# A change to a kernel

A Trainium2 kernel in raw Bass. Each change is traced through the code before it is run; then its result is given, and at the end why.

## The inputs

From the reference program:

~~~python
D_MODEL = 1024
BATCH = 1
SEQ = 512
DEPTH = 2
DEC_BATCH = 8
DEC_SEQ = 4
PAST_LEN = 512
PAGE_SIZE = 128
N_A_LAYERS = DEPTH // 2
N_B_LAYERS = DEPTH - N_A_LAYERS
D_FF = -(-8 * D_MODEL // (3 * 256)) * 256
CHUNK = 128
D_A = 2 * D_MODEL
A_GROUPS = 8
HEAD_DIM = 64
N_HEADS = D_MODEL // HEAD_DIM
N_KV_HEADS = 4
Q_PER_KV = N_HEADS // N_KV_HEADS
ROPE_DIM = HEAD_DIM // 4
ROPE_THETA = 500000.0
CMP_STRIDE = 16
CMP_LEN = 2 * CMP_STRIDE
SEL_BLOCK = 64
SEL_TOPK = 16
WINDOW = 512
Q_BLOCK = 128
N_BRANCH = 3
EPS = 1e-6
ATTN_SCALE = HEAD_DIM ** -0.5
kernel_name = 'yoco_gmlp_nsa_decode_step'
~~~

The reference program's inputs, by name, type and shape:

~~~text
x_prompt: float32 [1, 512, 1024]
x_sample: float32 [8, 4, 1024]
cache_kv_cmp: float32 [40, 128, 2, 4, 64]
cache_kv_slc: float32 [40, 128, 2, 4, 64]
state_kv_win: float32 [8, 512, 2, 4, 64]
page_table: int32 [8, 4]
norm_mix: float32 [2, 1024]
norm_ffn: float32 [2, 1024]
ffn_w_gate: float32 [2, 1024, 2816]
ffn_w_up: float32 [2, 1024, 2816]
ffn_w_down: float32 [2, 2816, 1024]
a_w_in: float32 [1, 1024, 4096]
a_ln_g: float32 [1, 2048]
a_ln_b: float32 [1, 2048]
a_w_spatial: float32 [1, 8, 128, 128]
a_b_spatial: float32 [1, 8, 128]
a_w_out: float32 [1, 2048, 1024]
kv_norm: float32 [1024]
kv_w: float32 [1024, 1536]
k_norm_cmp: float32 [64]
k_norm_slc: float32 [64]
k_norm_win: float32 [64]
cmp_pos_k: float32 [32, 64]
cmp_pos_v: float32 [32, 64]
cmp_w_k: float32 [32, 64, 64]
cmp_w_v: float32 [32, 64, 64]
b_w_in: float32 [1, 1024, 1072]
b_q_norm: float32 [1, 64]
b_w_out: float32 [1, 1024, 1024]
~~~

## The kernel

This version passes the check below. Parts that the changes do not touch are left out, as marked.

~~~python
import numpy as np
from contextlib import ExitStack
import concourse.bass as bass
from concourse import mybir
F32 = mybir.dt.float32
F32R = mybir.dt.float32r
I32 = mybir.dt.int32
ALU = mybir.AluOpType
ACT = mybir.ActivationFunctionType
AX = mybir.AxisListType
P = 128
D = 1024
KT = D // P
TP, NB, TS = 512, 8, 4
TD = NB * TS
T = TP + TD
HALF = T // 2
TT = TP // P + 1
PAD = TT * P - T
FF = 2816
DA = 2048
GA = 8
NH, NG, R, HD = 16, 4, 4, 64
NBR = 3
PAST, PAGE = 512, 128
PAGES = PAST // PAGE
NPOOL = 40
SUB, NCMP = 16, 31
NSEQ = 1 + NB
EPS = 1e-6
SCALE = HD ** -0.5
NEG = -1e30
FLOOR = -1e29
CW = 256
QT = TP // P
TILE_B = T * 4
ACTB = KT * TILE_B + PAD * 4
A_BASE = 1152
A_RAW = A_BASE
A_WH = A_RAW + 2 * KT * CW * 4
A_WL = A_WH + 2 * KT * CW * 4
A_HT = A_WL + 2 * KT * CW * 4
A_P0 = A_HT + KT * TILE_B
A_P1 = A_P0 + 2 * ACTB
A_P2 = A_P1 + 2 * ACTB
A_V = A_P2 + 2 * KT * TILE_B
A_SG = A_V + TT * DA * 4
A_C = A_SG + 2 * TILE_B
C_ID, C_ONE, C_KEPT = 0, 128, 256
C_TRIL, C_BD, C_REP, C_EARLY = 0, 128, 160, 192
C_BONE, C_CAUS, C_CMP = 0, 128, 256
# ... lines 52 to 54 left out
C_SEL = C_ROPE + TT * 16
C_HM = C_SEL + (NB // 2) * P
C_LATE = C_HM + NH
# ... lines 58 to 60 left out
    late = np.zeros((P, C_LATE), np.float32)
# ... lines 62 to 72 left out
    for qt in range(QT):
# ... lines 74 to 77 left out
    row = np.arange(P)
# ... lines 79 to 94 left out
        self.eng, self.sem, self.n, self.turn = eng, sem, 0, 0
    def put(self, ins):
        ins.then_inc(self.sem, 1)
        self.n += 1
    def settle(self):
        self.eng.wait_ge(self.sem, self.turn + self.n)
# ... lines 101 to 104 left out
        self.turn, self.at = i * per, self.n + per
# ... lines 106 to 112 left out
        self.unit = 0
        self.use = 0
        self.up = 0
    def take(self, items, units, up=0):
        at = (self.item, self.unit, self.use, self.up)
# ... lines 118 to 122 left out
def build_program(nc, x_prompt, x_sample, cache_kv_cmp, cache_kv_slc, state_kv_win, page_table,
# ... lines 124 to 131 left out
    def at(name, addr, shape, dt=F32):
        return nc.alloc_sbuf_tensor_at(name, shape, dt, offset=addr)
    def sem(name):
        return ctx.enter_context(nc.semaphore(name))
# ... lines 136 to 148 left out
    small = at("small", A_C + 1504, [P, 2, 16])
# ... lines 150 to 152 left out
    C_MS, C_RS, C_NIL = 48, 56, 64
    A_X = A_C + 1824
# ... lines 155 to 157 left out
    late = at("late", A_X, [P, C_LATE])
    hgain = at("hgain", A_X + C_LATE * 4, [P, 3, HD])
    gates = at("gates", A_X + C_LATE * 4 + 768, [P, TT, 3 * NH])
# ... lines 161 to 168 left out
    kvtok = at("kvtok", A_P2, [P, TT, NBR * 512])
    qTn = at("qTn", A_P2 + 30720, [P, KT, T])
    qTr = at("qTr", A_P2 + 30720 + KT * TILE_B, [P, KT, T])
    KTb = at("KTb", A_P2 + 30720 + 2 * KT * TILE_B, [P, 2, 2, PAST])
    knT = at("knT", A_P2 + 38912 + 2 * KT * TILE_B, [P, 2, 2, TD])
    assert A_P2 + 38912 + 2 * KT * TILE_B + 512 <= A_SG
    qtok = at("qtok", A_P0, [P, TT, D])
    gw = at("gw", A_P0 + 20480, [P, KT, 3 * NH])
    ksqt = at("ksqt", A_P0 + 22528, [P, TT, 512])
    qsqt = [at(f"qsqt{j}", A_V + 13312 + 5120 * j, [P, TT, CW]) for j in range(2)]
    gwh = at("gwh", A_V + 24576, [P, KT, 3 * NH], F32R)
    gwl = at("gwl", A_V + 26112, [P, KT, 3 * NH], F32R)
    gT = at("gT", A_V + 27648, [3 * NH, T])
    rt = at("rt", A_P0 + 32768, [P, 4, TT * NG * 8])
    assert 32768 + 16 * TT * NG * 8 <= 2 * ACTB
    W2 = at("W2", A_WH, [P, 2, SUB, HD])
    posr = at("posr", A_SG, [SUB, 2, P])
    posT = at("posT", A_SG + 1024, [P, 2, SUB])
    cbuf = [at(f"cbuf{j}", A_WH + 8192 + 8192 * j, [P, PAGES, 512]) for j in range(2)]
    T2 = at("T2", A_P1, [P, 2, NG, PAST])
    vc = at("vc", A_P0 + 20480, [NCMP, NSEQ, 256])
# ... lines 190 to 206 stand in the diff
    KTd = [KTb, at("KTd1", A_P2, [P, 2, 2, PAST])]
    gtmp = at("gtmp", A_SG + 2048, [P, NB // 2, NH, 3])
    PS = ctx.enter_context(nc.psum_tensor("PS", [P, 8, 512], F32))
    ident = cst[:, C_ID:C_ID + P]
    ones = cst[:, C_ONE:C_ONE + P]
# ... lines 212 to 229 left out
    s_out = sem("outputs_stored")
    tok_done = sem("token_major_stored")
    gate_mm, gate_done = sem("gate_products"), sem("gates_done")
    gw_hi, gw_lo, gate_st, gate_tr = sem("gate_weights_high"), sem("gate_weights_split"), sem("gates_stored"), sem("gates_turned")
    k_sq, k_ms, k_sd, k_done = sem("head_squares"), sem("head_means"), sem("head_deviations"), sem("heads_ready")
    t_done, t_evd, t_eva = sem("qk_transposed"), sem("qk_stored_dve"), sem("qk_stored_act")
    c_load = [sem("cmp_cache0"), sem("cmp_cache1")]
    c_tr, c_lo, c_up, c_mm, c_st = sem("cmp_transposed"), sem("cmp_lower"), sem("cmp_upper"), sem("cmp_products"), sem("cmp_stored")
# ... lines 238 to 244 stand in the diff
    kv_load = [sem(f"sample_cache{j}") for j in range(6)]
    d_tr, d_kd, d_ka = sem("sample_keys_transposed"), sem("sample_keys_dve"), sem("sample_keys_act")
    d_s, d_mx, d_ex, d_p = sem("sample_scores"), sem("sample_maxima"), sem("sample_exp"), sem("sample_probs")
    d_pt, d_ptd, d_pta, d_o, d_oe, d_ot, d_oh = (
        sem("sample_probsT"), sem("sample_probsT_dve"), sem("sample_probsT_act"), sem("sample_out"),
# ... lines 250 to 263 left out
    at_ffn = [take_ffn()]
    at_kv = plan.take(6, 6)
    at_q = plan.take(4, 4)
    at_wo = plan.take(4, 4)
# ... lines 268 to 276 stand in the diff
    def pair_of(c):
        return (act1, act2)[c % 2]
    def psum_u(ps, mt):
        return PS[:, 4 * ps + 2 * mt:4 * ps + 2 * mt + 2, 0:HALF]
    def cols(x, c, n=1):
        return x[:, bass.ds(c, n), :] if not isinstance(c, int) else x[:, c:c + n, :]
    block = ctx.enter_context(nc.Block())
    @block.sync
    def _(sp):
# ... lines 286 to 294 left out
        def segment(at, w, turns, c0=0, r0=0, kn=KT, w_b=None):
            item = at[0]
            with sp.Fori(0, turns) as i:
                for s in range(2):
                    if w_b is None:
                        c = sp.snap(c0 + (2 * i + s) * CW)
                        src = block_of(w, r0, kn, c)
                    else:
                        c = sp.snap(c0 + i * CW)
                        src = block_of((w, w_b)[s], r0, kn, c)
# ... lines 305 to 315 left out
        sp.dma_start(xtok[0:TD, QT, :], x_sample.rearrange("b t d -> (b t) d")).then_inc(s_x[QT], 16)
        segment(at_v, a_w_in[0], 4, c0=DA)
        for j, g in enumerate((a_ln_g, a_ln_b)):
            sp.dma_start(ln_gb[:, j, :], g.to_broadcast([P, DA])).then_inc(s_ln, 16)
# ... lines 320 to 328 left out
        sp.dma_start(a_v_sample[0].rearrange("b t d -> (b t) d"), vt[0:TD, QT, :]).then_inc(s_out, 16)
# ... lines 330 to 332 left out
        sp.dma_start(late[:, :], c_late).then_inc(s_late, 16)
        for j, g in enumerate((b_q_norm[0], k_norm_slc, k_norm_win)):
            sp.dma_start(hgain[:, j, :], g.rearrange("(o d) -> o d", o=1).to_broadcast([P, HD])).then_inc(s_late, 16)
        for g2 in range(2):
            sp.dma_start(knc[64 * g2:64 * g2 + 64, :], k_norm_cmp.rearrange("(d o) -> d o", o=1)).then_inc(s_late, 16)
# ... lines 338 to 341 left out
        sp.dma_start(gw[:, :, :], b_w_in[0][:, D:D + 3 * NH].rearrange("(k p) n -> p k n", p=P)).then_inc(s_gw, 16)
# ... lines 343 to 346 left out
        for dst, dst_s, br in ((kv_cmp_prompt, kv_cmp_sample, 0), (kv_slc_prompt, kv_slc_sample, 1),
                               (kv_win_prompt, None, 2)):
            sp.dma_start(dst[0].rearrange("(t p) a g d -> p t (a g d)", p=P),
                         kvtok[:, 0:QT, 512 * br:512 * br + 512]).then_inc(s_out, 16)
            if dst_s is not None:
                sp.dma_start(dst_s.rearrange("b t a g d -> (b t) (a g d)"),
                             kvtok[0:TD, QT, 512 * br:512 * br + 512]).then_inc(s_out, 16)
        for b in range(NB):
            sp.dma_start(kv_win_sample[b, PAST - TS:PAST].rearrange("t a g d -> t (a g d)"),
                         kvtok[TS * b:TS * b + TS, QT, 1024:1536]).then_inc(s_out, 16)
        sp.wait_ge(halves, 2 * (at_q[1] + 4))
        for j, w in enumerate((cmp_w_k, cmp_w_v)):
# ... lines 359 to 361 left out
        def pages(dst, src, b, sem_):
            for pg in range(PAGES):
                v = sp.value_load(ptab[0:1, b * PAGES + pg:b * PAGES + pg + 1], min_val=0, max_val=NPOOL - 1)
                row = src.rearrange("n s a g d -> (n s) (a g d)")[bass.ds(v * PAGE, PAGE), :]
                sp.dma_start(dst[:, pg, :], row).then_inc(sem_, 16)
        sp.wait_ge(s_ptab, 16)
        for b in range(NB):
            if b >= 2:
                sp.wait_ge(c_tr, 4 * b)
            pages(cbuf[b % 2], cache_kv_cmp, b, c_load[b % 2])
        def sample(b):
            j = b % len(slots)
# ... lines 374 to 384 stand in the diff
        sp.wait_ge(d_o, 1)
        for b in range(6, NB):
            sample(b)
        sp.wait_ge(d_o, 2)
        with sp.Fori(0, 2) as i:
            for s in range(2):
# ... lines 391 to 393 left out
                v = b_w_out[0][:, bass.ds(c, CW)].rearrange("(p g r d) n -> p g d r n", p=2, g=2, r=R)
                for g2 in range(2):
                    for p in range(2):
                        sp.dma_start(raw[64 * g2:64 * g2 + 64, s, R * p:R * p + R, :], v[p, g2]).then_inc(loaded[s], 16)
        ffn(1)
        for t in range(TT):
            m = P if t < QT else TD
            sp.wait_ge(y_evd, t + 1)
            sp.wait_ge(y_eva, t + 1)
            dst = y_prompt[0, t * P:(t + 1) * P, :] if t < QT else y_sample.rearrange("b t d -> (b t) d")
            sp.dma_start(dst, ytok[t % 2][0:m, :]).then_inc(y_st[t % 2], 16)
        sp.wait_ge(y_st[0], 48)
        sp.wait_ge(y_st[1], 32)
        sp.wait_ge(s_out, OUTS)
    @block.tensor
    def _(pe):
        def item_a(rs, ps, n, use, X, kn=KT, fresh=None):
            xh, xl = X
            def products(mt, k):
                for W, Xp, last in ((wh, xh, False), (wh, xl, False), (wl, xh, True)):
                    for h in range(2):
                        mm = pe.matmul(PS[:, 4 * ps + 2 * mt + h, 0:HALF], W[:, rs, k, mt * P:mt * P + P],
                                       Xp[:, k * T + h * HALF:k * T + h * HALF + HALF],
                                       start=(k == 0 and W is wh and Xp is xh), stop=(k == kn - 1 and last))
                if k == kn - 1:
                    mm.then_inc(halves, 1)
# ... lines 420 to 431 left out
        def item_b(rs, ps, n, use, X, kn=KT, fresh=None):
            xh, xl = X
            def products(t, k):
                a = k * T + t * P
                for Xp, W in ((xh, wh), (xh, wl), (xl, wh)):
                    mm = pe.matmul(PS[:, 4 * ps + t // 2, t % 2 * CW:t % 2 * CW + CW], Xp[:, a:a + P], W[:, rs, k, :],
# ... lines 438 to 440 left out
            if fresh is None:
                for t in range(TT):
                    if t in (0, QT):
                        pe.wait_ge(free[ps], 2 * use + (t == QT) + 1)
                    for k in range(KT):
                        mm = products(t, k)
                    if t in (QT - 1, QT):
                        mm.then_inc(halves, 1)
            else:
# ... lines 450 to 454 left out
                for t in range(1, TT, 2):
                    for k in range(KT):
                        mm = products(t, k)
                mm.then_inc(halves, 2)
        def segment(item, at, turns, X, kn=KT, fresh=None):
# ... lines 460 to 569 left out
        for br in range(2):
# ... lines 571 to 577 left out
        bank = t_bank(n)
        for br in range(2):
# ... lines 580 to 586 left out
        for t in range(TT):
            m = P if t < QT else TD
            tr = pe.transpose(PS[0:m, 0, t * 48:t * 48 + 48], gT[:, t * P:t * P + m], ident[0:3 * NH, 0:3 * NH])
        tr.then_inc(gate_tr, 1)
        def turn_queries(t, p, bank):
            m = P if t < QT else TD
            for r in range(R):
                tr = pe.transpose(PS[:, bank, r * P:r * P + m], qtok[0:m, t, (R * p + r) * P:(R * p + r + 1) * P],
# ... lines 595 to 598 left out
        for bp in range(NB // 2):
            mm = pe.matmul(PS[:, 5, 48 * bp:48 * bp + 48], late[0:TD, C_SEL + bp * P:C_SEL + (bp + 1) * P],
# ... lines 601 to 603 left out
        for j in range(2):
            tr = pe.transpose(PS[:, 0, j * SUB:j * SUB + SUB], posr[:, j, :], ident[0:SUB, 0:SUB])
# ... lines 606 to 610 left out
        for j in range(2):
            for g2 in range(2):
                for l in range(SUB):
                    mm = pe.matmul(PS[64 * g2:64 * g2 + 64, 0, j:j + 1], W2[:, j, l, :], posT[:, j, l:l + 1],
# ... lines 615 to 623 left out
        def cmp_finish(q):
            pe.wait_ge(n_sq, q + 1)
            if q >= 1:
                pe.wait_ge(n_ms, q)
                pe.wait_ge(vc_done, q)
# ... lines 629 to 631 left out
            for p in range(2):
                tr = pe.transpose(PS[0:NCMP, 7, P + p * P:2 * P + p * P], vcr[:, q, p, :], ident)
            tr.then_inc(vc_tr, 1)
        def cmp_turn(x):
# ... lines 636 to 638 left out
            for p in range(2):
# ... lines 640 to 643 left out
                for pg in range(PAGES):
                    c0 = 256 * j + P * p
                    rows = kvtok[:, pg, c0:c0 + P] if q == 0 else cbuf[(q - 1) % 2][:, pg, c0:c0 + P]
                    tr = pe.transpose(PS[:, m % 4, pg * P:pg * P + P], rows, ident)
                tr.then_inc(c_tr, 1)
        def cmp_mix(x):
# ... lines 650 to 654 left out
            for l in range(SUB):
                for g2 in range(2):
                    rows = T2[:, j, g2:NG:2, l:l + SUB * (NCMP - 1) + 1:SUB]
                    mm = pe.matmul(PS[64 * g2:64 * g2 + 64, 4 + x % 2, 0:2 * NCMP], W2[:, j, l, :], rows,
                                   start=(l == 0), stop=(l == SUB - 1))
            mm.then_inc(c_mm, 1)
        pe.wait_ge(c_fin, 1)
        cmp_turn(0)
        for x in range(2 * NSEQ):
            if x + 1 < 2 * NSEQ:
                cmp_turn(x + 1)
            if x == 1:
                pe.wait_ge(g_d, 1)
            if x >= 2 and x % 2 == 0:
                cmp_finish(x // 2 - 1)
            if 4 <= x < 4 + TQ:
# ... lines 671 to 726 stand in the diff
            C = slots[b % len(slots)]
            pe.wait_ge(kv_load[b % len(slots)], 16 * (PAGES + 1) * (b // len(slots) + 1))
            for br in range(2):
                for p in range(2):
                    if b >= 1:
                        pe.wait_ge((d_kd, d_ka)[p], 2 * (b - 1) + br + 1)
                    for pg in range(PAGES):
                        tr = pe.transpose(PS[:, 2 * br + p, pg * P:pg * P + P], C[:, br, pg, P * p:P * p + P], ident)
                    tr.then_inc(d_tr, 1)
        def d_scores(b):
            bp, s = b // 2, b % 2
            rows = slice(64 * s, 64 * s + 64)
            if bp >= 1 and s == 0:
                pe.wait_ge(d_ex, 5 * bp)
            for br in range(2):
                pe.wait_ge(d_kd, 2 * b + br + 1)
                pe.wait_ge(d_ka, 2 * b + br + 1)
                for p in range(2):
                    pe.matmul(PS[rows, 4 + br, :], Qbd[:, 1, p, b, :], KTd[s][:, br, p, :], start=(p == 0), stop=(p == 1))
# ... lines 746 to 748 left out
            for p in range(2):
                mm = pe.matmul(PS[rows, 6, 2 * TD:2 * TD + NCMP], Qbd[:, 0, p, b, :], kcr[:, 1 + b, p, :],
                               start=(p == 0), stop=(p == 1))
            mm.then_inc(d_s, 1)
        def d_turn(bp):
            pe.wait_ge(d_p, 3 * bp + 3)
            for br in range(2):
                for pg in range(PAGES):
                    c0 = br * (PAST + TD) + pg * P
                    pe.transpose(PS[:, br, pg * P:pg * P + P], PD[:, c0:c0 + P], ident)
            for br in range(2):
                c0 = br * (PAST + TD) + PAST
                pe.transpose(PS[0:TD, 2, br * P:br * P + P], PD[:, c0:c0 + TD], ident)
            c0 = 2 * (PAST + TD)
            pe.transpose(PS[0:NCMP, 2, 2 * P:3 * P], PD[:, c0:c0 + NCMP], ident).then_inc(d_pt, 1)
        def d_weigh(bp):
# ... lines 765 to 768 left out
            for s in range(2):
                C = slots[(2 * bp + s) % len(slots)]
                rows = slice(64 * s, 64 * s + 64)
                out = PS[rows, 7, 0:256]
                for br in range(2):
# ... lines 774 to 776 left out
                    c0 = 512 * (1 + br) + 256
                    pe.matmul(out, PTn[:, br, rows], kvtok[0:TD, QT, c0:c0 + 256], start=False, stop=False)
                mm = pe.matmul(out, PTn[0:NCMP, 2, rows], vc[:, 1 + 2 * bp + s, :], start=False, stop=True)
            mm.then_inc(d_o, 1)
        def d_back(bp):
            pe.wait_ge(d_oe, bp + 1)
            for p in range(2):
                tr = pe.transpose(PS[:, 7, 256 + P * p:256 + P * p + P], od[:, P * p:P * p + P], ident)
# ... lines 785 to 791 stand in the diff
        d_keys(3)
        for bp in range(NB // 2):
            if bp + 1 < NB // 2:
                d_scores(2 * bp + 2)
# ... lines 796 to 798 left out
            if 2 * bp + 4 < NB:
                d_keys(2 * bp + 4)
            d_back(bp)
            if 2 * bp + 4 < NB:
# ... lines 803 to 808 left out
        for t in range(TT):
            m = P if t < QT else TD
            for half in range(2):
                bank = 2 * (t % 4) + half
                if t >= 4:
                    pe.wait_ge((y_evd, y_eva)[half], t - 3)
                for j in range(4):
                    tr = pe.transpose(PS[0:m, bank, j * P:j * P + P], hT[:, 4 * half + j, t * P:t * P + m], ident)
                tr.then_inc(y_tr, 1)
    def turned(n):
        bank = 1 + n % 4 if n < TK + TQ else 6
# ... lines 820 to 845 left out
    def _(act):
        def split(rs, n, turn, unit=None):
# ... lines 848 to 851 left out
        def segment(at, turns, evac, tail=True):
            item, unit, use, up = at
# ... lines 854 to 928 left out
        def normalise(c):
            for t in range(TT):
                v = vt[:, t, 512 * c:512 * c + 512]
                act.activation(v, v, ACT.Identity, bias=stats[:, 40 + t:41 + t],
                               scale=stats[:, 32 + t:33 + t]).then_inc(v_norm, 1)
        normalise(0)
        for c in range(2):
            item, unit, use, up = at_mix[c]
# ... lines 937 to 965 left out
        for br in range(2):
            c0 = 512 * (1 + br)
# ... lines 968 to 972 left out
        for q in range(NG):
# ... lines 974 to 980 left out
            act.activation(qsqt[s][:, :, :].rearrange("p t (r d) -> p t r d", d=HD), query(q), ACT.Square).then_inc(k_sq, 1)
# ... lines 982 to 984 left out
        for h in range(2):
            act.wait_ge(gate_mm, h + 1)
            act.activation(gT[:, h * HALF:h * HALF + HALF], PS[0:3 * NH, 5 * h, 0:HALF], ACT.Copy).then_inc(gate_st, 1)
        def take(n):
            act.wait_ge(t_done, n + 1)
            dst, src = turned(n)
            act.activation(dst, src, ACT.Copy).then_inc(t_eva, 1)
# ... lines 992 to 999 left out
        def lower(x):
            for m in (2 * x, 2 * x + 1):
                act.wait_ge(c_tr, m + 1)
                two = T2[:, x % 2, 2 * (m % 2), :]
                act.activation(two[0:64, :], PS[0:64, m % 4, :], ACT.Copy).then_inc(c_lo, 1)
                act.activation(two[64:P, 0:PAST - SUB], PS[0:64, m % 4, SUB:PAST], ACT.Copy).then_inc(c_lo, 1)
        def cmp_finish(q):
            act.wait_ge(n_ms, q + 1)
            act.activation(krs[:, q, :, :], krs[:, q, :, :], ACT.Sqrt).then_inc(c_sq, 1)
            act.wait_ge(vc_tr, q + 1)
            act.activation(vc[:, q, :], PS[0:NCMP, 7, P:3 * P], ACT.Copy).then_inc(vc_done, 1)
        lower(0)
        for x in range(2 * NSEQ):
            if x + 1 < 2 * NSEQ:
                lower(x + 1)
            if x >= 2 and x % 2 == 0:
                cmp_finish(x // 2 - 1)
# ... lines 1017 to 1052 stand in the diff
            for br in range(2):
                act.wait_ge(d_tr, 4 * b + 2 * br + 2)
                act.activation(KTd[b % 2][:, br, 1, :], PS[:, 2 * br + 1, :], ACT.Copy).then_inc(d_ka, 1)
        def d_exps(bp):
            act.wait_ge(d_mx, bp + 1)
            W = PAST + TD
            for j, (c0, n, src, row) in enumerate(((0, PAST, PS[:, 4, :], 1), (W, PAST, PS[:, 5, :], 2),
                                                   (PAST, TD, PS[:, 6, 0:TD], 1), (W + PAST, TD, PS[:, 6, TD:2 * TD], 2),
                                                   (2 * W, NCMP, PS[:, 6, 2 * TD:2 * TD + NCMP], 0))):
                act.activation(PD[:, c0:c0 + n], src, ACT.Exp, bias=small[:, 0, 3 + row:4 + row], scale=SCALE,
                               accum_out=small[:, 0, 6 + j:7 + j]).then_inc(d_ex, 1)
# ... lines 1064 to 1068 left out
        for bp in range(NB // 2):
            act.wait_ge(d_pt, bp + 1)
            act.activation(PTd[:, 4:8, :].rearrange("p k t -> p (k t)"), PS[:, 1, :], ACT.Copy).then_inc(d_pta, 1)
# ... lines 1072 to 1074 left out
            act.activation(od[:, :], PS[:, 7, 0:256], ACT.Copy).then_inc(d_oe, 1)
# ... lines 1076 to 1078 left out
            for p in range(2):
                for g2 in range(2):
                    act.activation(head_out(oT, p, g2, bp), head_psum(p, g2), ACT.Copy).then_inc(d_oh, 1)
            if 2 * bp + 4 < NB:
                d_keys(2 * bp + 5)
        act.wait_ge(d_oh, 4 * (NB // 2))
        split(0, at_wo[0], at_wo[0] // 2)
        for k in range(KT):
            act.activation(act0[0][:, k * T:(k + 1) * T], oT[:, k, :], ACT.Copy).then_inc(o_hi, 1)
# ... lines 1088 to 1099 left out
    def _(dve):
        link = Link(dve, dstep)
# ... lines 1102 to 1105 left out
        def segment(at, turns, evac, tail=True, steps=0):
            item, unit, use, up = at
# ... lines 1108 to 1294 left out
        for br in range(2):
# ... lines 1296 to 1299 left out
        for br in range(2):
            heads(key(br), 20 * br, 1 + br)
        for br in range(2):
# ... lines 1303 to 1348 left out
        def cmp_mean(q):
            dve.wait_ge(n_sum, q + 1)
            dve.wait_ge(vc_tr, q + 1)
            dve.tensor_scalar(krs[:, q, :, :].rearrange("p a n -> p (a n)"), PS[:, 7, 0:2 * NCMP], 1.0 / HD, EPS,
                              ALU.mult, ALU.add).then_inc(n_ms, 1)
        def cmp_norm(q):
# ... lines 1355 to 1357 left out
            dve.scalar_tensor_tensor(out=k, in0=k, scalar=knc[:, :], in1=r, op0=ALU.mult, op1=ALU.mult).then_inc(n_done, 1)
        def sample_queries(kind):
            q = (qTn, qTr)[kind]
            for p in range(2):
                for g2 in range(2):
                    g = 2 * p + g2
                    dst = Qbd[64 * g2:64 * g2 + 64, kind, p, :, 16 * g:16 * g + 16].rearrange("q b (r t) -> q b r t", r=R)
                    src = q[64 * g2:64 * g2 + 64, R * p:R * p + R, TP:T].rearrange("q r (b t) -> q b r t", b=NB)
                    dve.tensor_copy(dst, src).then_inc(q_bd, 1)
        upper(0)
        for x in range(2 * NSEQ):
# ... lines 1369 to 1373 left out
            if 1 <= x <= 2 * TT and x % 2 == 1:
                dve.wait_ge(t_done, TK + 2 * t + 2)
                rope_products(rows(t), NH, t, 0)
            elif 1 <= x <= 2 * TT:
                link.settle()
                rope_sums(rows(t), NH, t, 0)
                link.settle()
                dve.memset(small[:, 1, 2:3], 0.0).then_inc(k_done, 1)
            dve.wait_ge(c_mm, x + 1)
            q = x // 2
            dst = (kcr, vcr)[x % 2][:, q, :, :].rearrange("p a n -> p (a n)")
            dve.tensor_scalar(dst, PS[:, 4 + x % 2, 0:2 * NCMP], cbias[:, x % 2:x % 2 + 1], None, ALU.add).then_inc(c_st, 1)
            if x % 2 == 0:
                dve.wait_ge(c_st, x + 1)
                dve.tensor_tensor(ksq[:, q, :, :], kcr[:, q, :, :], kcr[:, q, :, :], ALU.mult).then_inc(n_sq, 1)
                if x >= 2:
                    cmp_norm(q - 1)
            if x == 4 + TQ:
                link(dve.memset(Qbd[:, :, :, :, :], 0.0))
                sample_queries(0)
            if x == 5 + TQ:
                dve.wait_ge(t_evd, (TK + TQ + 1) // 2)
                dve.wait_ge(t_eva, (TK + TQ) // 2 + TQ)
# ... lines 1397 to 1439 stand in the diff
                dve.wait_ge(s_out, OUTS)
            for br in range(2):
                dve.wait_ge(d_tr, 4 * b + 2 * br + 1)
                dve.tensor_copy(KTd[b % 2][:, br, 0, :], PS[:, 2 * br, :]).then_inc(d_kd, 1)
        def d_maxima(bp):
            dve.wait_ge(d_s, 2 * bp + 2)
            w = PS[:, 5, 0:TS]
            link.put(dve.tensor_tensor(w, w, late[:, C_WIN:C_WIN + TS], ALU.add))
            v = PS[:, 6, 0:2 * TD].rearrange("p (b t) -> p b t", b=2)
            link(dve.tensor_tensor(v, v, late[:, C_NEW + bp * TD:C_NEW + (bp + 1) * TD].unsqueeze(1).to_broadcast([P, 2, TD]), ALU.add))
            link.put(dve.tensor_reduce(small[:, 1, 2:4], v, AX.X, ALU.max))
            link.put(dve.tensor_reduce(small[:, 0, 0:1], PS[:, 6, 2 * TD:2 * TD + NCMP], AX.X, ALU.max))
            link(dve.tensor_reduce(small[:, 1, 0:2], PS[:, 4:6, :], AX.X, ALU.max))
            link(dve.tensor_tensor(small[:, 0, 1:3], small[:, 1, 0:2], small[:, 1, 2:4], ALU.max))
            dve.tensor_scalar(small[:, 0, 3:6], small[:, 0, 0:3], FLOOR, -SCALE, ALU.max, ALU.mult).then_inc(d_mx, 1)
        def d_scale(bp):
            dve.wait_ge(d_ex, 5 * bp + 5)
            f = small[:, 1, 4:7]
# ... lines 1458 to 1462 left out
            for j, (c0, n) in enumerate(((2 * W, NCMP), (0, W), (W, W))):
                v = PD[:, c0:c0 + n]
                dve.tensor_scalar(v, v, small[:, 1, 4 + j:5 + j], None, ALU.mult).then_inc(d_p, 1)
# ... lines 1466 to 1470 left out
        for bp in range(NB // 2):
# ... lines 1472 to 1475 left out
            dve.tensor_copy(PTn[0:NCMP, 2, :], PS[0:NCMP, 2, 2 * P:3 * P]).then_inc(d_ptd, 1)
            if bp + 1 < NB // 2:
                d_maxima(bp + 1)
            if 2 * bp + 4 < NB:
# ... lines 1480 to 1482 left out
        for k in range(KT):
            dve.wait_ge(o_hi, k + 1)
            dve.tensor_tensor(act0[1][:, k * T:(k + 1) * T], oT[:, k, :], act0[0][:, k * T:(k + 1) * T].bitcast(F32),
                              ALU.subtract).then_inc(o_lo, 1)
# ... lines 1487 to 1489 left out
        ffn(1)
        for t in range(TT):
            m = P if t < QT else TD
            dve.wait_ge(y_tr, 2 * t + 1)
# ... lines 1494 to 1499 stand in the diff
          'kv_norm', 'kv_w', 'k_norm_cmp', 'k_norm_slc', 'k_norm_win', 'cmp_pos_k', 'cmp_pos_v', 'cmp_w_k', 'cmp_w_v',
          'b_w_in', 'b_q_norm', 'b_w_out']
OUTPUTS = [("y_prompt", (1, TP, D)), ("y_sample", (NB, TS, D)),
           ("kv_cmp_prompt", (1, TP, 2, NG, HD)), ("kv_cmp_sample", (NB, TS, 2, NG, HD)),
           ("kv_slc_prompt", (1, TP, 2, NG, HD)), ("kv_slc_sample", (NB, TS, 2, NG, HD)),
           ("kv_win_prompt", (1, TP, 2, NG, HD)), ("kv_win_sample", (NB, PAST, 2, NG, HD)),
           ("a_v_sample", (1, NB, TS, DA))]
# ... lines 1507 to 1521 left out
~~~

## The check

Each version is built for the chip and then run in the instruction-level simulator with its race detector on. The run must end, and the outputs must be finite and agree with the reference within bounds. A version can fail by a data race, a semaphore race, a deadlock, NaN or inf, wrong values, a read of memory that it has not written, or a refusal by the build. The simulator fills memory that was never written with NaN and refuses most reads of bytes that still belong to an earlier tile.

## Change 1, to the kernel above

~~~diff
--- before.py
+++ after.py
@@ -190,17 +190,21 @@
     kcr = at("kcr", A_P0 + 29696, [P, NSEQ, 2, NCMP])
     vcr = at("vcr", A_P1 + 16384, [P, NSEQ, 2, NCMP])
     ksq = at("ksq", A_P1 + 18688, [P, NSEQ, 2, NCMP])
-    krs = at("krs", A_P1 + 20992, [P, NSEQ, 2, NCMP])
+    krs = at("krs", A_WH + 24576, [P, NSEQ, 2, NCMP])
     oT = at("oT", A_P1, [P, KT, T])
-    PTs = at("PTs", A_P1 + KT * TILE_B, [P, 2, PAST])
-    PTc = at("PTc", A_P1 + KT * TILE_B + 4096, [NCMP, P])
-    Qbd = at("Qbd", A_P1 + 23552, [P, 2, 2, NB, 64])
-    PB = [at(f"PB{j}", A_P0 + 4224 * j, [P, 2 * PAST + 32]) for j in range(3)]
+    Qbd = at("Qbd", A_P1 + 21504, [P, 2, 2, NB, 64])
+    PB = at("PB", A_P0, [P, 4, 2, PAST])
+    ecmp = at("ecmp", A_P0 + 8192, [P, 4, NH, 32])
+    vcz = at("vcz", A_P0 + 16384, [P, NG, R, HD])
+    PTs = [at(f"PTs{j}", a, [P, 2, PAST]) for j, a in enumerate((A_SG, A_P1 + 17408, A_P1 + 29696))]
+    PTc = kvtok[:, 0:QT, 0:NG * P]
+    hst = at("hst", A_P1 + 33792, [P, 4, 8])
+    cstat = at("cstat", A_P1 + 33920, [P, 2, 4, NH])
     PD = at("PD", A_P0, [P, 2 * (PAST + TD) + 32])
     PTd = at("PTd", A_P0 + 4608, [P, 8, P])
     PTn = at("PTn", A_P0 + 8704, [TD, 3, P])
     od = at("od", A_P0 + 10240, [P, 256])
-    assert 3 * 4224 <= 20480 and A_P0 + 29696 + 2232 <= A_P1 and 23552 + 8192 <= 2 * ACTB
+    assert A_P0 + 29696 + 2232 <= A_P1 and 34432 <= 2 * ACTB
     slots = [at(f"cache{j}", a, [P, 2, PAGES, 512])
              for j, a in enumerate((A_WH, A_WL, A_RAW, A_P2 + 30720, A_P2 + 30720 + 16384, A_P2 + 8192))]
     ytok = [at(f"ytok{j}", A_P1 + 4096 * j, [P, D]) for j in range(2)]
@@ -238,7 +242,10 @@
     c_ss, c_sd, c_fin = sem("cmp_position_products"), sem("cmp_positions_turned"), sem("cmp_bias_ready")
     n_sq, n_sum, n_ms, n_done = sem("cmp_squares"), sem("cmp_square_sums"), sem("cmp_mean_squares"), sem("cmp_keys_ready")
     vc_tr, vc_done = sem("cmp_values_transposed"), sem("cmp_values_ready")
-    a_s, a_mx, a_ex, a_p = sem("scores_done"), sem("row_maxima"), sem("exponentials"), sem("probs_scaled")
+    a_s, a_mx, a_ex, a_f, a_p = sem("scores_done"), sem("row_maxima"), sem("exponentials"), sem("inverse_sums"), sem("probs_scaled")
+    z_set, z_fill, b_s, b_sh, b_ex, b_p, b_pt, b_pe = (
+        sem("block_buffers_zeroed"), sem("block_values_placed"), sem("block_scores"), sem("block_scores_shifted"),
+        sem("block_exponentials"), sem("block_probs"), sem("block_probs_transposed"), sem("block_probsT_stored"))
     a_pt, a_ptd, a_pta, a_o, a_oh = (sem("probs_transposed"), sem("probsT_dve"), sem("probsT_act"),
                                      sem("heads_out"), sem("heads_stored"))
     q_bd, g_sel, g_d = sem("sample_queries"), sem("sample_gate_rows"), sem("sample_gates")
@@ -268,9 +275,14 @@
     at_ffn.append(take_ffn())
     ITEMS = plan.item
     BEFORE_NORM = [at_mixd[1], at_ffn[0]["down", 2], at_wo]
-    UNITS = QT * NH
-    def unit_of(u):
-        return u // NH, u % NH
+    PAIRS = QT * NH // 2
+    HALVES = 2 * PAIRS
+    def pair(u):
+        return u // (NH // 2), u % (NH // 2) // R, u % R
+    def block_column(qt, p, r):
+        return qt % 2 * 2 * R + p * R + r
+    def head(p, g2, r):
+        return (2 * p + g2) * R + r
     TK, TQ = 5, 2 * TT
     T_END = TK + 2 * TQ
     OUTS = 16 * (NB + 1 + 5 + NB)
@@ -374,11 +386,11 @@
             pages(slots[j][:, 0], cache_kv_slc, b, kv_load[j])
             sp.dma_start(slots[j][:, 1],
                          state_kv_win[b].rearrange("(g p) a h d -> p g (a h d)", p=PAGE)).then_inc(kv_load[j], 16)
-        sp.wait_ge(c_mm, 2 * NSEQ)
+        sp.wait_ge(n_done, NSEQ)
         sp.wait_ge(w_ready, at_wo[0] + 2)
         for b in range(3):
             sample(b)
-        sp.wait_ge(a_o, UNITS)
+        sp.wait_ge(a_o, HALVES)
         sp.wait_ge(s_out, OUTS)
         for b in range(3, 6):
             sample(b)
@@ -671,56 +683,79 @@
                 turn_roped(x - 4)
             cmp_mix(x)
         cmp_finish(NSEQ - 1)
-        def unit(u):
-            qt, h = unit_of(u)
-            g, r = h // R, h % R
-            return qt, g, r, g // 2, g % 2
-        def scores(u):
-            qt, g, r, p, g2 = unit(u)
-            lo, hi = 64 * g2, 64 * g2 + 64
-            q_cols = slice(qt * P, qt * P + P)
-            if u >= 2:
-                pe.wait_ge(a_ex, 3 * (u - 1))
-            for br in range(2):
-                pe.matmul(PS[:, 2 * (u % 2) + br, 0:(qt + 1) * P], qTr[lo:hi, R * p + r, q_cols],
-                          KTb[lo:hi, br, p, 0:(qt + 1) * P], start=True, stop=True)
-            if u >= 1:
-                pe.wait_ge(a_ex, 3 * (u - 1) + 1)
-            pe.matmul(PS[:, 4, 0:NCMP], qTn[lo:hi, R * p + r, q_cols], kcr[lo:hi, 0, p, :],
-                      start=True, stop=True).then_inc(a_s, 1)
-        def turn_probs(u):
-            qt, g, r, p, g2 = unit(u)
-            pe.wait_ge(a_p, 3 * u + 3)
-            for br in range(2):
+        def block_scores():
+            for qt in range(QT):
+                for p in range(2):
+                    for r in range(R):
+                        for g2 in range(2):
+                            lo, hi = 64 * g2, 64 * g2 + 64
+                            bank, c0 = 4 + 2 * (qt // 2) + g2, 32 * block_column(qt, p, r)
+                            mm = pe.matmul(PS[:, bank, c0:c0 + NCMP], qTn[lo:hi, R * p + r, qt * P:qt * P + P],
+                                           kcr[lo:hi, 0, p, :], start=True, stop=True)
+            mm.then_inc(b_s, 1)
+        def block_turn():
+            pe.wait_ge(b_p, 1)
+            for qt in range(QT):
+                for g in range(NG):
+                    c = block_column(qt, g // 2, 0)
+                    tr = pe.transpose(PS[:, 4 + qt, g * P:g * P + P],
+                                      ecmp[:, 2 * (qt // 2) + g % 2, c:c + R, :].rearrange("p r n -> p (r n)"), ident)
+                tr.then_inc(b_pt, 1)
+        def scores(v):
+            (qt, p, r), br = pair(v // 2), v % 2
+            if v >= 2:
+                pe.wait_ge(a_ex, 2 * (v - 1))
+            for g2 in range(2):
+                lo, hi = 64 * g2, 64 * g2 + 64
+                mm = pe.matmul(PS[:, 2 * br + g2, 0:(qt + 1) * P], qTr[lo:hi, R * p + r, qt * P:qt * P + P],
+                               KTb[lo:hi, br, p, 0:(qt + 1) * P], start=True, stop=True)
+            mm.then_inc(a_s, 1)
+        def turn_probs(v):
+            qt = pair(v // 2)[0]
+            pe.wait_ge(a_p, 2 * v + 2)
+            for g2 in range(2):
+                e = 2 * v + g2
+                if e >= 3:
+                    pe.wait_ge((a_pta, a_ptd)[(e - 3) % 2], (e - 3) // 2 + 1)
+                else:
+                    pe.wait_ge(b_pe, QT)
                 for kt in range(qt + 1):
-                    pe.transpose(PS[:, 5 + br, kt * P:kt * P + P], PB[u % 3][:, br * PAST + kt * P:br * PAST + kt * P + P], ident)
-            if u == 0:
-                pe.wait_ge(n_ms, NSEQ)
-                pe.wait_ge(vc_done, NSEQ)
-            if u >= 1:
+                    tr = pe.transpose(PS[:, 5 + e % 3, kt * P:kt * P + P], PB[:, v % 4, g2, kt * P:kt * P + P], ident)
+                tr.then_inc(a_pt, 1)
+        def weigh(v):
+            u, br = v // 2, v % 2
+            qt, p, r = pair(u)
+            pe.wait_ge(a_pta, v + 1)
+            pe.wait_ge(a_ptd, v + 1)
+            if br == 0 and u >= 1:
                 pe.wait_ge(a_oh, u)
-            pe.transpose(PS[0:NCMP, 7, 0:P], PB[u % 3][:, 2 * PAST:2 * PAST + NCMP], ident).then_inc(a_pt, 1)
-        def weigh(u):
-            qt, g, r, p, g2 = unit(u)
-            out = PS[64 * g2:64 * g2 + 64, 7, P:2 * P]
-            pe.wait_ge(a_ptd, 2 * u + 2)
-            pe.wait_ge(a_pta, u + 1)
-            for br in range(2):
-                for kt in range(qt + 1):
-                    c0 = 512 * (1 + br) + 256 + HD * g
-                    pe.matmul(out, kvtok[:, kt, c0:c0 + HD], PTs[:, br, kt * P:kt * P + P],
-                              start=(br == 0 and kt == 0), stop=False)
-            pe.matmul(out, vc[:, 0, HD * g:HD * g + HD], PTc[:, :], start=False, stop=True).then_inc(a_o, 1)
+            for kt in range(qt + 1):
+                for g2 in range(2):
+                    c0 = 512 * (1 + br) + 256 + HD * (2 * p + g2)
+                    mm = pe.matmul(PS[64 * g2:64 * g2 + 64, 4, 0:P], kvtok[:, kt, c0:c0 + HD],
+                                   PTs[v % 3][:, g2, kt * P:kt * P + P], start=(br == 0 and kt == 0), stop=False)
+            if br == 1:
+                for g2 in range(2):
+                    g = 2 * p + g2
+                    mm = pe.matmul(PS[64 * g2:64 * g2 + 64, 4, 0:P], vcz[:, g, r, :], PTc[:, qt, g * P:g * P + P],
+                                   start=False, stop=True)
+            mm.then_inc(a_o, 1)
         pe.wait_ge(t_evd, (TK + TQ + 1) // 2)
         pe.wait_ge(t_eva, (TK + TQ) // 2 + TQ)
         pe.wait_ge(n_done, 1)
-        for i in range(UNITS + 3):
-            if i < UNITS:
+        pe.wait_ge(n_ms, NSEQ)
+        pe.wait_ge(vc_done, NSEQ)
+        block_scores()
+        for i in range(HALVES + 5):
+            if i < HALVES:
                 scores(i)
-            if i >= 3:
-                weigh(i - 3)
-            if 2 <= i < UNITS + 2:
-                turn_probs(i - 2)
+            if i == 2:
+                block_turn()
+                pe.wait_ge(z_fill, R)
+            if i >= 5:
+                weigh(i - 5)
+            if 3 <= i < HALVES + 3:
+                turn_probs(i - 3)
         pe.wait_ge(q_bd, 8)
         pe.wait_ge(n_done, NSEQ)
         def d_keys(b):
@@ -785,7 +820,7 @@
             tr.then_inc(d_ot, 1)
         d_keys(0)
         d_keys(1)
-        pe.wait_ge(a_oh, UNITS)
+        pe.wait_ge(a_oh, PAIRS)
         d_scores(0)
         d_scores(1)
         d_keys(2)
@@ -1017,36 +1052,44 @@
             if 4 <= x < 4 + TQ:
                 take(TK + TQ + x - 4)
         cmp_finish(NSEQ - 1)
-        def exps(u):
-            qt, par = unit_of(u)[0], u % 2
-            row = PB[u % 3]
+        act.wait_ge(z_set, 2)
+        for r in range(R):
+            act.activation(vcz[32 * r:32 * r + NCMP, :, r, :], vc[:, 0, :].rearrange("n (g d) -> n g d", g=NG),
+                           ACT.Copy).then_inc(z_fill, 1)
+        def exps(v):
+            qt, br = pair(v // 2)[0], v % 2
             W = (qt + 1) * P
-            act.wait_ge(a_mx, u + 1)
-            if u >= 3:
-                act.wait_ge(a_pt, u - 2)
-            for j, (dst, src) in enumerate(((row[:, 2 * PAST:2 * PAST + NCMP], PS[:, 4, 0:NCMP]),
-                                            (row[:, 0:W], PS[:, 2 * par, 0:W]),
-                                            (row[:, PAST:PAST + W], PS[:, 2 * par + 1, 0:W]))):
-                act.activation(dst, src, ACT.Exp, bias=small[:, par, 3 + j:4 + j], scale=SCALE,
-                               accum_out=small[:, par, 6 + j:7 + j]).then_inc(a_ex, 1)
+            act.wait_ge(a_mx, v + 1)
+            if v >= 4:
+                act.wait_ge(a_pt, 2 * v - 6)
+            for g2 in range(2):
+                act.activation(PB[:, v % 4, g2, 0:W], PS[:, 2 * br + g2, 0:W], ACT.Exp, bias=hst[:, v % 4, 2 + g2:3 + g2],
+                               scale=SCALE, accum_out=hst[:, v % 4, 4 + g2:5 + g2]).then_inc(a_ex, 1)
         def heads_out(u):
-            qt, h = unit_of(u)
-            g, r = h // R, h % R
-            lo = 64 * (g % 2)
-            act.wait_ge(a_o, u + 1)
-            act.activation(oT[lo:lo + 64, R * (g // 2) + r, qt * P:qt * P + P], PS[lo:lo + 64, 7, P:2 * P],
-                           ACT.Copy).then_inc(a_oh, 1)
-        def probs_turned(u):
-            W = (unit_of(u)[0] + 1) * P
-            act.wait_ge(a_pt, u + 1)
-            act.activation(PTs[:, 0, 0:W], PS[:, 5, 0:W], ACT.Copy).then_inc(a_pta, 1)
-        for i in range(UNITS + 3):
-            if i >= 3:
-                heads_out(i - 3)
-            if i < UNITS:
+            qt, p, r = pair(u)
+            act.wait_ge(a_o, 2 * u + 2)
+            act.activation(oT[:, R * p + r, qt * P:qt * P + P], PS[:, 4, 0:P], ACT.Copy).then_inc(a_oh, 1)
+        def probs_turned(v):
+            u = v // 2
+            W = (pair(u)[0] + 1) * P
+            act.wait_ge(a_pt, 2 * v + 1)
+            if v >= 3:
+                act.wait_ge(a_o, v - 2)
+            act.activation(PTs[v % 3][:, 0, 0:W], PS[:, 5 + 2 * v % 3, 0:W], ACT.Copy).then_inc(a_pta, 1)
+        act.wait_ge(b_sh, 1)
+        act.activation(ecmp[:, :, :, 0:NCMP], ecmp[:, :, :, 0:NCMP], ACT.Exp, scale=SCALE).then_inc(b_ex, 1)
+        for i in range(HALVES + 6):
+            if i >= 7 and i % 2 == 1:
+                heads_out((i - 7) // 2)
+            if i < HALVES:
                 exps(i)
-            if 2 <= i < UNITS + 2:
-                probs_turned(i - 2)
+            if i == 1:
+                act.wait_ge(s_out, OUTS)
+                for qt in range(QT):
+                    act.wait_ge(b_pt, qt + 1)
+                    act.activation(PTc[:, qt, :], PS[:, 4 + qt, :], ACT.Copy).then_inc(b_pe, 1)
+            if 3 <= i < HALVES + 3:
+                probs_turned(i - 3)
         def d_keys(b):
             if b == 1:
                 act.wait_ge(s_out, OUTS)
@@ -1397,43 +1440,63 @@
                 sample_queries(1)
         cmp_mean(NSEQ - 1)
         cmp_norm(NSEQ - 1)
-        for i in range(UNITS + 2):
-            new, old, par = i < UNITS, 1 <= i <= UNITS, i % 2
-            qt = unit_of(i)[0]
-            f = small[:, 1 - par, 9:12]
-            S2 = PS[:, 2 * par:2 * par + 2, :]
-            c = PS[:, 4, 0:NCMP]
-            if new:
-                dve.wait_ge(a_s, i + 1)
-                d = S2[:, :, qt * P:qt * P + P]
-                link.put(dve.tensor_tensor(d, d, late[:, C_CAUS:C_CAUS + P].unsqueeze(1).to_broadcast([P, 2, P]), ALU.add))
-                link.put(dve.tensor_tensor(c, c, late[:, C_CMP + qt * NCMP:C_CMP + (qt + 1) * NCMP], ALU.add))
-            if old:
-                dve.wait_ge(a_ex, 3 * i)
-                link.put(dve.tensor_scalar(f, small[:, 1 - par, 6:9], 1e-30, None, ALU.max))
-            link.settle()
-            if new:
-                link.put(dve.tensor_reduce(small[:, par, 1:3], S2[:, :, 0:(qt + 1) * P], AX.X, ALU.max))
-                link.put(dve.tensor_reduce(small[:, par, 0:1], c, AX.X, ALU.max))
-            if old:
-                link.put(dve.reciprocal(f, f))
-            link.settle()
-            if new:
-                dve.tensor_scalar(small[:, par, 3:6], small[:, par, 0:3], FLOOR, -SCALE, ALU.max, ALU.mult).then_inc(a_mx, 1)
-            if old:
-                u = i - 1
-                t, h = unit_of(u)
-                W = (t + 1) * P
-                link(dve.tensor_tensor(f, f, gates[:, t, 3 * h:3 * h + 3], ALU.mult))
-                for j, (c0, n) in enumerate(((2 * PAST, NCMP), (0, W), (PAST, W))):
-                    v = PB[u % 3][:, c0:c0 + n]
-                    dve.tensor_scalar(v, v, f[:, j:j + 1], None, ALU.mult).then_inc(a_p, 1)
-            if i >= 2:
-                u = i - 2
-                W = (unit_of(u)[0] + 1) * P
-                dve.wait_ge(a_pt, u + 1)
-                dve.tensor_copy(PTs[:, 1, 0:W], PS[:, 6, 0:W]).then_inc(a_ptd, 1)
-                dve.tensor_copy(PTc[:, :], PS[0:NCMP, 7, 0:P]).then_inc(a_ptd, 1)
+        def maxima(v):
+            qt, br = pair(v // 2)[0], v % 2
+            st = hst[:, v % 4, :]
+            S2 = PS[:, 2 * br:2 * br + 2, :]
+            d = S2[:, :, qt * P:qt * P + P]
+            dve.wait_ge(a_s, v + 1)
+            link(dve.tensor_tensor(d, d, late[:, C_CAUS:C_CAUS + P].unsqueeze(1).to_broadcast([P, 2, P]), ALU.add))
+            link(dve.tensor_reduce(st[:, 0:2], S2[:, :, 0:(qt + 1) * P], AX.X, ALU.max))
+            dve.tensor_scalar(st[:, 2:4], st[:, 0:2], FLOOR, -SCALE, ALU.max, ALU.mult).then_inc(a_mx, 1)
+        def inverse_sums(v):
+            f = hst[:, v % 4, 6:8]
+            dve.wait_ge(a_ex, 2 * v + 2)
+            link(dve.tensor_scalar(f, hst[:, v % 4, 4:6], 1e-30, None, ALU.max))
+            dve.reciprocal(f, f).then_inc(a_f, 1)
+        def probs_turned(v):
+            u = v // 2
+            W = (pair(u)[0] + 1) * P
+            dve.wait_ge(a_pt, 2 * v + 2)
+            if v >= 3:
+                dve.wait_ge(a_o, v - 2)
+            dve.tensor_copy(PTs[v % 3][:, 1, 0:W], PS[:, 5 + (2 * v + 1) % 3, 0:W]).then_inc(a_ptd, 1)
+        e = ecmp[:, :, :, 0:NCMP]
+        top, f = cstat[:, 0, :, :], cstat[:, 1, :, :]
+        def spread(x):
+            return x.unsqueeze(3).to_broadcast([P, 4, NH, NCMP])
+        dve.wait_ge(z_set, 2)
+        dve.wait_ge(b_s, 1)
+        for bank in range(4):
+            qt = bank // 2 * 2
+            mask = late[:, C_CMP + qt * NCMP:C_CMP + (qt + 2) * NCMP].rearrange("p (q n) -> p q n", q=2)
+            link.put(dve.tensor_tensor(
+                ecmp[:, bank, :, :].rearrange("p (q h) n -> p q h n", q=2)[:, :, :, 0:NCMP],
+                PS[:, 4 + bank, :].rearrange("p (q h n) -> p q h n", q=2, n=32)[:, :, :, 0:NCMP],
+                mask.unsqueeze(2).to_broadcast([P, 2, 2 * R, NCMP]), ALU.add))
+        link.settle()
+        link(dve.tensor_reduce(top, e, AX.X, ALU.max))
+        link(dve.tensor_scalar(top, top, FLOOR, None, ALU.max))
+        dve.tensor_tensor(e, e, spread(top), ALU.subtract).then_inc(b_sh, 1)
+        maxima(0)
+        dve.wait_ge(b_ex, 1)
+        link(dve.tensor_reduce(f, e, AX.X, ALU.add))
+        link(dve.tensor_scalar(f, f, 1e-30, None, ALU.max))
+        link(dve.reciprocal(f, f))
+        for bank in range(4):
+            qt, g2 = bank // 2 * 2, bank % 2
+            g = gates[:, qt:qt + 2, :].rearrange("p q (x g r j) -> p (q x) g r j", x=2, g=2, r=R)[:, :, g2, :, 0]
+            x = f[:, bank, :].rearrange("p (q r) -> p q r", r=R)
+            link.put(dve.tensor_tensor(x, x, g, ALU.mult))
+        link.settle()
+        dve.tensor_tensor(e, e, spread(f), ALU.mult).then_inc(b_p, 1)
+        for i in range(HALVES + 3):
+            if 1 <= i < HALVES:
+                maxima(i)
+            if 1 <= i <= HALVES:
+                inverse_sums(i - 1)
+            if i >= 3:
+                probs_turned(i - 3)
         W = PAST + TD
         def d_keys(b):
             if b == 1:
@@ -1494,6 +1557,18 @@
             if t >= 2:
                 dve.wait_ge(y_st[t % 2], 16 * (t // 2))
             dve.tensor_copy(ytok[t % 2][0:m, 0:512], PS[0:m, 2 * (t % 4), :]).then_inc(y_evd, 1)
+    @block.gpsimd
+    def _(pool):
+        pool.wait_ge(t_eva, (TK + TQ) // 2 + TQ)
+        pool.memset(ecmp[:, :, :, :], 0.0).then_inc(z_set, 1)
+        pool.memset(vcz[:, :, :, :], 0.0).then_inc(z_set, 1)
+        for v in range(HALVES):
+            (qt, p, r), br = pair(v // 2), v % 2
+            pool.wait_ge(a_f, v + 1)
+            for g2 in range(2):
+                x = PB[:, v % 4, g2, 0:(qt + 1) * P]
+                c = 3 * head(p, g2, r) + 1 + br
+                pool.tensor_scalar(x, x, hst[:, v % 4, 6 + g2:7 + g2], gates[:, qt, c:c + 1], ALU.mult, ALU.mult).then_inc(a_p, 1)
     ctx.close()
 INPUTS = ['x_prompt', 'x_sample', 'cache_kv_cmp', 'cache_kv_slc', 'state_kv_win', 'page_table', 'norm_mix', 'norm_ffn',
           'ffn_w_gate', 'ffn_w_up', 'ffn_w_down', 'a_w_in', 'a_ln_g', 'a_ln_b', 'a_w_spatial', 'a_b_spatial', 'a_w_out',
~~~

### Trace

1. The hunks in order.
 - Buffers: `krs` goes to A_WH+24576 and `Qbd` to A_P1+21504. `PB` becomes four slots. `ecmp`, `vcz`, three `PTs`, `PTc` (a view of `kvtok`), `hst` and `cstat` are new.
 - Semaphores: `a_f`, `z_set`, `z_fill` and the `b_*` set are new.
 - Indices: `PAIRS`=32, `HALVES`=64, `pair`, `block_column`, `head`.
 - SP: waits on `n_done` and on `a_o` at `HALVES`.
 - PE: block scores and turn, banks 4-7; scores, banks 0-3; turned probabilities, banks 5-7; output, bank 4.
 - PE tail: `a_oh` at `PAIRS`.
 - ACT, DVE: loops over halves.
 - GpSimd: two memsets and the probability scaling.

2. Bytes from A_P0. `PB` is 4·2·512·4=16384, at 0..16384. `ecmp` is 8192, at 8192..16384. `vcz` is 4096, ending at 20480, where `vc` starts and ends at 29696. So `ecmp` shares bytes with PB slots 2 and 3. Can exps(2) overwrite `ecmp` early? ACT at i=1 waits `b_pt` 1..4 before it reaches exps(2), and those are the last PE reads of `ecmp`. DVE wrote it before `b_p`, which PE waited on. The overlap is ordered.

3. Bytes from A_P1. `vcr` ends at 18616 and `ksq` at 20920. `PTs[1]` is 17408..21504, `Qbd` 21504..29696, `PTs[2]` ends at 33792, `hst` at 33920 and `cstat` at 34432, under 35584. Does `PTs[1]` destroy live `vcr` or `ksq`? Its first writers wait on `a_pt`, which PE raises after all its cmp_finish transposes and sums. `Qbd` is zeroed at x=14, when `vcr` and `ksq` are live, but it starts past 20920.

4. `krs` is 24576..26808 from A_WH, past cbuf1's end at 24576, and inside slot 1 (A_WL, 16384 bytes). SP now does `sp.wait_ge(n_done, NSEQ)` before sample(1). The last cmp_norm reads `krs`, so the wait covers it; that norm also follows every `c_mm` wait, so the removed wait is implied.

5. `PTs[0]` is 4096 bytes at A_SG, over `posr`, `posT` and `gtmp` (2048..2816). The printed PE flow finishes position products before `c_fin` and has `g_d` waited at x=1. The DVE lines using `gtmp` are left out, and so is whether d_scale reads it; its name and the `C_HM` mask suggest a temporary, but printed lines do not settle it.

6. `PTc` covers kvtok columns 0:512 of tiles 0..3. Readers are the kv_cmp_prompt DMA and cmp_turn for q=0. ACT does `act.wait_ge(s_out, OUTS)` first, and `b_pt` follows cmp_turn on PE. Could that wait hang? The printed output stores that raise `s_out` are issued before SP's attention waits, and none of them follows `sp.wait_ge(a_o, HALVES)`. Slot 5 (A_P2+8192) loads only after `a_o` reaches 64.

7. The GpSimd memsets cover old `qtok` bytes (0..20480). The wait `t_eva` ≥ 7+10=17 is ACT's last take, n=24, so every PE transpose of `qtok` is done and DVE's rope writes precede those.

8. Layout of the block part. For qt=3, p=1, r=2, g2=1: bank 7, column 8+4+2=14, matching ecmp bank 3. The transpose takes ecmp bank 2·1+1, columns 12..15, giving partitions 32r+n. `vcz` is filled at rows 32r..32r+30 for that r and is zero elsewhere, so each r picks its own rows. Pads are memset zero. The gate view merges (q x) at stride 24 (48=2·24) and takes j=0; the column order is q, p, r, as block_column gives. A fully masked row gives -1e30+1e29, exp 0, sum clamped to 1e-30, product 0. Finite.

9. PSUM before block_scores: banks 4 and 5 last read at `c_st`, 6 by ACT takes, 7 by n_ms and vc_done. PE waits `t_eva`, `n_ms` 9 and `vc_done` 9; n_ms(8) comes after the last c_st on DVE's queue. Different row tiles (g2) write different banks, as the Trainium skill's PSUM page requires. In weigh, the two g2 groups share bank 4 but sit in different quadrants, so one start cannot clear the other's bits.

10. First trips. scores(0) and (1) need nothing. scores(2) waits `a_ex` 2: exps(0) follows `a_mx` 1 from maxima(0), which DVE issues before its `b_ex` wait. block_turn waits `b_p`, which needs only `b_ex`. exps(1) needs `a_mx` 2, after `b_p`, with scores(1) already done. ACT's `b_pt` waits need scores(2) and block_turn, both free. turn_probs(0) waits `a_p` 2 and `b_pe` 4. No cycle appears.

11. Bank rotation. e=3 uses bank 5 and waits `a_pta` 1, the evacuation of e=0. e=4 uses bank 6, `a_ptd` 1 for e=1. e=5 uses bank 7, `a_pta` 2 for e=2 (v=1, g2=0). ACT reads 5+(2v)%3, the same bank. PTs: v=3 waits `a_o` 1, weigh(0).

12. Middle. exps(6) waits `a_pt` 6, both transposes of v=2 (slot 2). heads_out(0) at ACT i=7 needs `a_o` 2, from weigh(1) at PE i=6; weigh(2) at i=7 needs `a_oh` 1. These meet. `hst` slot reuse: inverse_sums(v) follows exps(v), which waited for the turn of v-4, itself after GpSimd's `a_p`. Last: weigh(63) at i=68, heads_out(31) at i=69, `a_oh`=32=PAIRS, `a_o`=64.

13. Legality. GpSimd touches only SBUF. DVE tensor_tensor has one PSUM input and at most three free dims. The z_fill copies start at partitions 0, 32, 64, 96. The vc[:,0] they read was ordered long before by the vc_done/vc_tr exchange.

14. Tail. d_keys(0) rewrites banks 0-3 after weigh(63) waited `a_pta` 64, which follows exps(63). Banks 5-7 are free by the same waits, and bank 4 by `a_oh` 32.

15. Weighing. No printed line leaves an access open. The riskiest is `ecmp` sharing PB slots 2 and 3, closed by ACT's `b_pt` waits at i=1. The residue is the hidden `gtmp` use and the merged rearrange of `gates`. The forecast is a pass.

Verdict before the run: it passes the check (chance of passing: 82 in 100).

### Result

The version passed the check. It also gave the right result on a Trainium2 chip.

## Why change 1 passed

A near version failed with a data race:

~~~text
PsumBankConflict: PSUM bank conflict (core 0): Activation READ(PS) and the earlier PE WRITE(PS) both use PSUM bank 4, partitions 0-31, and nothing orders them: the earlier instruction is PE instruction #8142 and engine Activation is only synchronized with PE instructions through #8137.
Prior Instruction I-7572 :  PE Matmult wait:S[probsT_dve]>=3 out=[dt.float32@PS_set+2176:[[4096, 64], [1, 128]]] in=[dt.float32@PTs2_114_set:[[1024, 128], [1, 128]], dt.float32@kvtok_82_set+768:[[7680, 128], [1, 64]]] start_tensor_calc=True stop_tensor_calc=False tile_size=(128, 64) tile_position=(0, 0) 
[cut]
~~~

From that version to this one:

~~~diff
--- before.py
+++ after.py
@@ -726,18 +726,17 @@
             u, br = v // 2, v % 2
             qt, p, r = pair(u)
-            c = P * (u % 2)
             pe.wait_ge(a_pta, v + 1)
             pe.wait_ge(a_ptd, v + 1)
-            if br == 0 and u >= 2:
-                pe.wait_ge(a_oh, u - 1)
+            if br == 0 and u >= 1:
+                pe.wait_ge(a_oh, u)
             for kt in range(qt + 1):
                 for g2 in range(2):
                     c0 = 512 * (1 + br) + 256 + HD * (2 * p + g2)
-                    mm = pe.matmul(PS[64 * g2:64 * g2 + 64, 4, c:c + P], kvtok[:, kt, c0:c0 + HD],
+                    mm = pe.matmul(PS[64 * g2:64 * g2 + 64, 4, 0:P], kvtok[:, kt, c0:c0 + HD],
                                    PTs[v % 3][:, g2, kt * P:kt * P + P], start=(br == 0 and kt == 0), stop=False)
             if br == 1:
                 for g2 in range(2):
                     g = 2 * p + g2
-                    mm = pe.matmul(PS[64 * g2:64 * g2 + 64, 4, c:c + P], vcz[:, g, r, :], PTc[:, qt, g * P:g * P + P],
+                    mm = pe.matmul(PS[64 * g2:64 * g2 + 64, 4, 0:P], vcz[:, g, r, :], PTc[:, qt, g * P:g * P + P],
                                    start=False, stop=True)
             mm.then_inc(a_o, 1)
@@ -1069,7 +1068,6 @@
         def heads_out(u):
             qt, p, r = pair(u)
-            c = P * (u % 2)
             act.wait_ge(a_o, 2 * u + 2)
-            act.activation(oT[:, R * p + r, qt * P:qt * P + P], PS[:, 4, c:c + P], ACT.Copy).then_inc(a_oh, 1)
+            act.activation(oT[:, R * p + r, qt * P:qt * P + P], PS[:, 4, 0:P], ACT.Copy).then_inc(a_oh, 1)
         def probs_turned(v):
             u = v // 2
@@ -1082,4 +1080,6 @@
         act.activation(ecmp[:, :, :, 0:NCMP], ecmp[:, :, :, 0:NCMP], ACT.Exp, scale=SCALE).then_inc(b_ex, 1)
         for i in range(HALVES + 6):
+            if i >= 7 and i % 2 == 1:
+                heads_out((i - 7) // 2)
             if i < HALVES:
                 exps(i)
@@ -1089,6 +1089,4 @@
                     act.wait_ge(b_pt, qt + 1)
                     act.activation(PTc[:, qt, :], PS[:, 4 + qt, :], ACT.Copy).then_inc(b_pe, 1)
-            if i >= 6 and i % 2 == 0:
-                heads_out((i - 6) // 2)
             if 3 <= i < HALVES + 3:
                 probs_turned(i - 3)
~~~

The place that could most easily have broken is PSUM bank 4, which holds the output of every pair. Without a wait, PE could start pair u there while ACT is still copying out pair u-1. The line `if br == 0 and u >= 1: pe.wait_ge(a_oh, u)` stops the first matmul of pair u until `heads_out(u-1)` has completed.

The near version alternated two column ranges, `c = P * (u % 2)`, and waited only `if br == 0 and u >= 2: pe.wait_ge(a_oh, u - 1)`. This protects the same columns but not the bank.

Its message fits: the PE write goes to PS+2176 = 4·512+128, bank 4 from column 128. It reads `PTs2` under `probsT_dve>=3`, so it is `weigh(2)`, u=1, where the near version had no `a_oh` wait. The ACT read is likely `heads_out(0)` on columns 0:128, since ACT was synchronized with PE only through #8137, likely the end of `weigh(1)`.

The deciding rule is in the message and in the Trainium skill's PSUM page: two engines conflict by bank and 32-partition quadrant, even at disjoint columns. The change uses columns 0:P only, with the wait one pair tighter. Before pair 0, `pe.wait_ge(b_pe, QT)` orders ACT's `PTc` read of bank 4.

The trace in hindsight. The forecast was right. Step 12 holds the deciding fact, "weigh(2) at i=7 needs `a_oh` 1", but uses it only to show that the waits meet. Step 9 compares the two PE groups in bank 4, and step 14 covers the bank only at the tail. No step asks whether ACT's copy can meet PE's next write. Step 15 names `ecmp` over PB slots 2 and 3 as riskiest; that overlap is real and is closed by the `b_pt` waits, but the near run failed elsewhere.

Step 5 rests on left-out `gtmp` lines, and step 15 leaves that and the `gates` rearrange open; the pass settles both for the check, and the chip gave the right result.

To carry over. When an accumulator's evacuation on another engine overlaps the next group's matmuls, check that the next group's first write waits for the evacuation of every earlier group in that bank and quadrant; disjoint columns do not separate them.
